# A change to a kernel

A Trainium2 kernel in raw Bass. Each change is traced through the code before it is run; then its result is given, and at the end why.

## The inputs

From the reference program:

~~~python
D_MODEL = 1024
BATCH = 1
SEQ = 2048
DEPTH = 1
GRID_W = 64
CTX_LEN = 256
MIX_W = D_MODEL
HEAD_DIM = 64
GDN_W = MIX_W // 2
HGRN_W = MIX_W - GDN_W
GDN_HEADS = GDN_W // HEAD_DIM
HGRN_HEADS = HGRN_W // HEAD_DIM
CONV_W = 3
CHUNK = 64
D_FF = 4 * D_MODEL
N_MOD = 6
EPS = 1e-6
LB_FLOOR = 1e-30
IN_SIZES = (3 * GDN_W, GDN_W, 4 * GDN_HEADS, HGRN_W, HGRN_W, HGRN_W, HGRN_W, HGRN_W)
N_IN = 4 * GDN_W + 4 * GDN_HEADS + 5 * HGRN_W
kernel_name = 'hybrid_gdn_hgrn2_prefix_dit'
_drawn_inputs = setup_inputs
def setup_inputs(seed: int = 0) -> dict:
    key = jax.random.key(seed)
    ks = jax.random.split(key, 20)
    nrm = lambda k, shape, s: jax.random.normal(k, shape, jnp.float32) * s
    x = nrm(ks[0], (BATCH, SEQ, D_MODEL), 1.0)
    c = nrm(ks[1], (BATCH, D_MODEL), 1.0)
    ctx = nrm(ks[2], (BATCH, CTX_LEN, D_MODEL), 1.0)
    c_ctx = nrm(ks[3], (D_MODEL,), 1.0)
    w_mod = nrm(ks[4], (DEPTH, D_MODEL, N_MOD * D_MODEL), D_MODEL ** -0.5)
    b_mod = nrm(ks[5], (DEPTH, N_MOD * D_MODEL), 0.02)
    norm1_g = 1.0 + nrm(ks[6], (DEPTH, D_MODEL), 0.05)
    norm2_g = 1.0 + nrm(ks[7], (DEPTH, D_MODEL), 0.05)
    w_in = nrm(ks[8], (DEPTH, D_MODEL, N_IN), D_MODEL ** -0.5)
    conv_w = nrm(ks[9], (DEPTH, CONV_W, 3 * GDN_W), CONV_W ** -0.5)
    a_log = jnp.log(jax.random.uniform(ks[10], (DEPTH, 2, GDN_HEADS), jnp.float32, 1.0, 16.0))
    dt_bias = jnp.log(jnp.expm1(jax.random.uniform(ks[11], (DEPTH, 2, GDN_HEADS), jnp.float32, 1e-3, 1e-1)))
    gdn_norm_g = 1.0 + nrm(ks[12], (DEPTH, HEAD_DIM), 0.05)
    hgrn_norm_g = 1.0 + nrm(ks[13], (DEPTH, HEAD_DIM), 0.05)
    lb_logits = nrm(ks[14], (DEPTH, 2, HGRN_W), 0.5)
    w_out = nrm(ks[15], (DEPTH, MIX_W, D_MODEL), MIX_W ** -0.5)
    w_mlp1 = nrm(ks[16], (DEPTH, D_MODEL, D_FF), D_MODEL ** -0.5)
    w_mlp2 = nrm(ks[17], (DEPTH, D_FF, D_MODEL), D_FF ** -0.5)
    final_g = 1.0 + nrm(ks[18], (D_MODEL,), 0.05)
    return {'x': x, 'c': c, 'ctx': ctx, 'c_ctx': c_ctx, 'w_mod': w_mod, 'b_mod': b_mod,
            'norm1_g': norm1_g, 'norm2_g': norm2_g, 'w_in': w_in, 'conv_w': conv_w,
            'a_log': a_log, 'dt_bias': dt_bias, 'gdn_norm_g': gdn_norm_g, 'hgrn_norm_g': hgrn_norm_g,
            'lb_logits': lb_logits, 'w_out': w_out, 'w_mlp1': w_mlp1, 'w_mlp2': w_mlp2, 'final_g': final_g}
def setup_inputs(seed=0):
    import zlib
    import numpy as np
    out = dict(_drawn_inputs(seed))
    spreads = {}
    factors = {'ctx': 6.992, 'c_ctx': 5.646, 'gdn_norm_g': 3.738, 'hgrn_norm_g': 4.815}
    for name, (base, spread) in spreads.items():
        noise = np.random.default_rng([zlib.crc32(name.encode()), seed]).standard_normal(out[name].shape)
        drawn = base * np.exp(spread * noise) if base else spread * noise
        out[name] = __import__('jax').numpy.asarray(drawn.astype(out[name].dtype))
    for name, factor in factors.items():
        out[name] = (out[name] * factor).astype(out[name].dtype)
    return out
~~~

## The kernel

This version passes the check below. Parts that the changes do not touch are left out, as marked.

~~~python
from contextlib import ExitStack
import numpy as np
import concourse.bass as bass
from concourse import mybir
from concourse.alu_op_type import AluOpType as ALU
F32 = mybir.dt.float32
F32R = mybir.dt.float32r
I32 = mybir.dt.int32
ACT = mybir.ActivationFunctionType
AX_X = mybir.AxisListType.X
ds = bass.ds
P = 128
D = 1024
KT = D // P
SEQ, CTX = 2048, 256
TOK = CTX + SEQ
HD = 64
HEADS = 8
# ... lines 19 to 21 left out
CH = 64
NCH = TOK // CH
CCH = CTX // CH
SPOS = CTX + SEQ + CTX
C2 = 128
NL2, NC2 = SEQ // C2, CTX // C2
FF = 4 * D
FT = FF // P
TB = 512
# ... lines 31 to 33 left out
V_BMOD, V_G1, V_G2, V_GF, V_CONV, V_LB, V_GDN, V_HGRN, V_END = 0, 48, 56, 64, 72, 108, 116, 117, 118
K_ID, K_ONE, K_BD = 0, 1, 2
K_INCL, K_EYE, K_L1T, K_LV, K_SEL, K_LAST = 3, 4, 5, 6, 16, 18
K_PAIR = 20
# ... lines 38 to 44 stand in the diff
    m = np.zeros((K_END, P, P), np.float32)
    half = r // CH == c // CH
# ... lines 47 to 52 stand in the diff
    m[K_L1T] = (u // 2 == w // 2) & np.where(back, u > w, u < w)
    for k, s in enumerate((2, 4, 8, 16, 32)):
        blk = u // (2 * s) == w // (2 * s)
        ul, wl = u // s % 2 == 0, w // s % 2 == 0
        m[K_LV + 2 * k] = blk & ul & ~wl
        m[K_LV + 2 * k + 1] = blk & ~ul & wl
    m[K_SEL] = half & (r % CH == CH - 1)
    m[K_SEL + 1] = half & (r % CH == 0)
    m[K_LAST] = r == np.where(back, P - 1, CH - 1)
    m[K_LAST + 1] = r == np.where(back, CH, 0)
    for k in range(7):
        m[K_PAIR + k] = (r >> k + 1 == c >> k + 1) & (r >> k != c >> k)
    for x in range(2):
        m[K_PICK, x * HD:(x + 1) * HD, 2 * (NW_SUM - 1) + x] = 1
        for b in range(NW_SUM):
            m[K_SPREAD + b, 2 * b + x, x * HD:(x + 1) * HD] = 1
# ... lines 69 to 75 left out
def phase_front(nc, e):
# ... lines 77 to 80 left out
    with nc.cleanup_on_exit(), ExitStack() as ctx:
        def sb(n, s, dt=F32):
            return ctx.enter_context(nc.sbuf_tensor(n, s, dt))
        def sem(n):
            return nc.alloc_semaphore(name="n_" + n)
# ... lines 86 to 110 left out
        sq_act, sq_dve, root, inv, diag_ready, bc_ready = (
            sem("sq_a"), sem("sq_d"), sem("root"), sem("inv"), sem("diag"), sem("bc"))
# ... lines 113 to 119 left out
        with nc.Block() as block:
            @block.sync
            def _(sp):
                sp.dma_start(crow[0:8, :], e.c.rearrange("o (r n) -> (o r) n", n=P)).then_inc(crow_in, 16)
                sp.dma_start(crow[8:16, :], e.c_ctx.rearrange("(r n) -> r n", n=P)).then_inc(crow_in, 16)
                sp.dma_start(e.cst[:, :, :], e.consts[:, 0:3, :]).then_inc(const_in, 16)
# ... lines 126 to 159 left out
            def _(pe):
# ... lines 161 to 176 left out
                def spread(b):
                    pe.wait_ge(diag_ready, b + 1)
                    if b >= 2:
                        pe.wait_ge(u_ready, 8 * (b - 1))
                    for a in range(BLOCKS[b][0]):
                        last = nc.tensor.matmul(mp[:, b % 2, a * P:(a + 1) * P], e.ones, diag[:, a, :], start=True, stop=True)
                    last.then_inc(bc_ready, 1)
# ... lines 184 to 200 left out
                spread(0)
                for k in range(3, KT):
                    turn(0, k)
                for b in range(1, 1 + NB):
                    turn(b, 0)
                    spread(b)
# ... lines 207 to 209 left out
            def _(act):
# ... lines 211 to 228 left out
                def square(b, a):
                    t = T0[b] + a
                    tile_in(act, b, a)
                    n = sq_counts(b - 1)[0] if b else 0
                    if n + a:
                        act.wait_ge(sq_act, n + a)
                    nc.scalar.activation(junk[:, :].rearrange("p (i t) -> p i t", t=TB), x_tile(b, a), ACT.Square,
                                         accum_out=ss[:, t:t + 1]).then_inc(sq_act, 1)
                def roots(b):
# ... lines 238 to 241 left out
                    nc.scalar.activation(rs[:, t:t + n], ss[:, t:t + n], ACT.Sqrt, bias=e.eps[:, :], scale=1.0 / D).then_inc(root, 1)
# ... lines 243 to 254 left out
                for a in range(2):
                    square(0, a)
                roots(0)
                for a in range(3):
                    square(1, a)
# ... lines 260 to 262 left out
                for b in range(1 + NB):
                    for k in range(KT + 1):
# ... lines 265 to 268 left out
                        if 1 <= b < NB and 3 <= k < 6:
                            square(b + 1, k - 3)
# ... lines 271 to 273 left out
            def _(dve):
# ... lines 275 to 282 left out
                dve.reciprocal(tmp[:, :], tmp2[:, :]).then_inc(chain, 1)
# ... lines 284 to 294 left out
                def square(b):
                    t = T0[b] + 3
                    tile_in(dve, b, 3)
                    if b > 1:
                        dve.wait_ge(mrow_act, 1)
                        dve.wait_ge(mrow_dve, 1)
                        dve.wait_ge(sq_dve, b - 1)
                    nc.vector.scalar_tensor_tensor(mp[:, 2:4, :] if b > 1 else ur[:, 0:2, :], x_tile(b, 3), 1.0, x_tile(b, 3), ALU.mult, ALU.mult,
                                                   accum_out=ss[:, t:t + 1]).then_inc(sq_dve, 1)
                def inverse(b):
                    t, n = T0[b], BLOCKS[b][0]
                    dve.wait_ge(root, b + 1)
                    dve.reciprocal(rs[:, t:t + n], rs[:, t:t + n]).then_inc(inv, 1)
                    dve.wait_ge(inv, b + 1)
                    if b:
                        dve.wait_ge(bc_ready, b)
                    for a in range(n):
                        last = dve.tensor_scalar(diag[:, a, :], e.ident, rs[:, t + a:t + a + 1], None, ALU.mult)
                    last.then_inc(diag_ready, 1)
# ... lines 314 to 333 left out
                inverse(0)
                square(1)
# ... lines 336 to 348 left out
                for b in range(1 + NB):
                    for k in range(KT + 1):
# ... lines 351 to 354 left out
                        if b == 0 and k == 2:
                            inverse(1)
                        if 1 <= b < NB and k == 4:
                            square(b + 1)
                        if 1 <= b < NB and k == 7:
                            inverse(b + 1)
# ... lines 361 to 365 left out
def phase_project(nc, e):
    with ExitStack() as ctx:
        def sb(n, s, dt=F32):
            return ctx.enter_context(nc.sbuf_tensor(n, s, dt))
        def sem(n):
            return ctx.enter_context(nc.semaphore(n))
        raw = e.p_raw
        whi = sb("p_whi", [P, 2, KT, P], F32R)
# ... lines 374 to 380 stand in the diff
        mw, macc = sb("p_mw", [P, 2, TB]), sb("p_macc", [P, TB])
        w_in = e.p_w_in
        mw_in = [sem("p_mw_in0"), sem("p_mw_in1")]
        m_part, m_acc, m_sums = sem("p_m_part"), sem("p_m_acc"), sem("p_m_sums")
# ... lines 385 to 389 left out
        act_y, sq_ready, ss_done, root_ready, inv_ready, mul_done = (
# ... lines 391 to 397 left out
        def blocks_of(has_ctx):
            out = [(0, CTX, 0, 1, None)] if has_ctx else []
            return out + [(b + 1, TB, CTX + TB * b, CTX + 2 + TB * b, b) for b in range(NB)]
        FULL = blocks_of(True)
# ... lines 402 to 407 stand in the diff
        def bank_read(m, j):
            return group_no(m, (0, 2, 3, 4, 4)[j])
        def tap(m, w):
            return e.cols[:, V_CONV + w * QKV + m:V_CONV + w * QKV + m + 1]
        class Count:
            pass
        def walk(one_kind):
            b = Count()
            b.tile, b.group, b.out, b.ready, b.acty, b.par, b.mul = 1 + QKV, 5 + 5 * QKV, 64 * QKV // 2, QKV // 2, 5 * QKV, 0, 5 * QK
# ... lines 417 to 428 left out
        def dst_of(kind, i, u):
            t = i * 2 + u
            if kind in ("ga", "gb"):
                s = e.sga if kind == "ga" else e.sgb
                return [(s[ds(t, 1), :, :], yrow[u][:, 0:SEQ])]
            if kind == "hq":
                return [(e.shq[ds(t, 1), :, :], yrow[u][:, 0:SEQ])]
            if kind == "hv":
                return [(e.shv[ds(t, 1), :, :], yrow[u][:, :])]
            d = 0 if kind == "hff" else 1
            out = []
            for s, row in ((e.shf, yrow[u]), (e.shk, srow)):
                for h in range(2):
                    out.append((s[ds(t * 2 + h, 1), d * HD:(d + 1) * HD, :], row[h * HD:(h + 1) * HD, :]))
            return out
# ... lines 444 to 449 stand in the diff
                    sp.wait_ge(w_lo, m + 2)
                    sp.dma_start(raw[:, (m + 1) % 2], win[:, :, (m + 2) * P:(m + 3) * P]).then_inc(w_in[(m + 1) % 2], 16)
                def store_ab(dst, rows, src, d):
                    dst = dst.rearrange("c h t -> h c t")
                    for q in range(4):
                        r = src[32 * q + rows:32 * q + rows + HEADS, :].rearrange("h (c t) -> h c t", t=CH)
                        n = TB // CH
# ... lines 457 to 467 left out
                def store(m):
                    y = yrow[m % 2]
                    sp.wait_ge(y_ready[m % 2], m // 2 + 1)
                    k, t = divmod(m, TILES)
                    for h in range(2):
                        d = e.skqv[t % 2 * HD:(t % 2 + 1) * HD, :, t // 2 * 2 + (1, 0, 2)[k] * PAIRS + h, :]
                        r = y[h * HD:(h + 1) * HD, :].rearrange("p (c t) -> p c t", t=CH)
# ... lines 475 to 499 left out
            def _(pe):
                def group(q, blk, m):
                    bank, n, _, _, _ = blk
                    for k in range(KT):
                        for j, (w, h) in enumerate(((whi, e.h_hi), (whi, e.h_lo), (wlo, e.h_hi))):
                            last = nc.tensor.matmul(pg[0:m, bank, 0:n], w[:, q, k, 0:m], h[bank][:, k, :],
                                                    start=(k == 0 and j == 0), stop=(k == KT - 1 and j == 2))
                    last.then_inc(group_full, 1)
                def narrow():
                    steps = [(0, lambda q: slice(CH * q, CH * q + CH), lambda q: 0), (None, lambda q: slice(0, TB), lambda q: q + 1)]
                    for first, cols_of, bank_of in steps:
                        for k in range(KT):
                            for half in (e.h_hi, e.h_lo):
                                for q in range(4):
                                    bank, c = bank_of(q), cols_of(q)
                                    last = nc.tensor.matmul(pg[32 * q:32 * q + AB_W, bank, c], raw[:, 0, k, 0:AB_W],
                                                            half[bank][:, k, c].bitcast(F32),
                                                            start=(k == 0 and half is e.h_hi), stop=(k == KT - 1 and half is e.h_lo))
                                    if first is None and k == KT - 1 and half is e.h_lo:
                                        last.then_inc(group_full, 1)
                        if first is not None:
# ... lines 521 to 533 stand in the diff
                    for s in range(TB // P):
                        last = nc.tensor.matmul(modps[:, c * 4 + s:c * 4 + s + 1], macc[:, s * P:(s + 1) * P],
                                                e.ones[:, 0:1], start=True, stop=True)
                    last.then_inc(m_sums, 1)
                for m in range(QKV):
                    pe.wait_ge(w_lo, m + 2)
# ... lines 540 to 555 stand in the diff
                    bl = blocks_of(has)
                    n = len(bl)
                    late = 1 if kind == "ga" else 0
                    with pe.Fori(0, TILES // 2) as i:
# ... lines 560 to 597 left out
            def _(act):
# ... lines 599 to 605 left out
                for j, (bank, _, _, _, lat) in enumerate(FULL):
                    act.wait_ge(group_full, j + 1)
                    for q in (range(4) if lat is None else (lat,)):
                        r = slice(32 * q, 32 * q + 32)
                        src = pg[r, bank, CH * q:CH * (q + 1)] if lat is None else pg[r, bank, :]
                        to = slice(TB, AL) if lat is None else slice(0, TB)
# ... lines 612 to 623 left out
                def begin(m, j):
                    bank, w, at, _, _ = FULL[j]
                    act.wait_ge(group_full, group_no(m, j))
                    if j == 0:
                        if m == 1:
                            act.wait_ge(ab_out, 16 * 32)
                        elif m:
                            act.wait_ge(y_out[m % 2], 64 * (m // 2))
                    nc.scalar.activation(yrow[m % 2][:, at:at + w], pg[:, bank, 0:w], ACT.Copy, scale=tap(m, 1)).then_inc(begun, 1)
                def silu(m, j):
                    _, w, at, _, _ = FULL[j]
# ... lines 635 to 682 stand in the diff
                def one_kind(kind, col, has, b):
                    bl = blocks_of(has)
                    n = len(bl)
                    with act.Fori(0, TILES // 2) as i:
                        for u in range(2):
# ... lines 688 to 692 left out
                            for j, (bank, w, at, _, lat) in enumerate(bl):
# ... lines 694 to 699 left out
                                src = pg[:, bank, 0:w]
                                base = 0 if has else CTX
                                if lat is not None and kind in ("hq", "hff", "hfb", "hv"):
                                    src = src.rearrange("p (r c) -> p r c", c=GRID_W)
                                    def put(row, back=kind == "hfb"):
                                        v = row[:, CTX - base:CTX - base + SEQ]
# ... lines 706 to 711 left out
                                last = nc.scalar.activation(put(yrow[u]), src, f)
                                if kind in ("hff", "hfb"):
                                    last = nc.scalar.activation(put(srow), src, ACT.Sigmoid, scale=-1.0)
                                last.then_inc(group_free, 1)
                            act.wait_ge(group_free, i * (2 * n) + (b.group + (u + 1) * n))
                            act.sem_inc(act_y, n)
# ... lines 718 to 721 left out
            def _(dve):
# ... lines 723 to 737 left out
                def gate_scans():
                    g, z = ab_g, ab_m
                    dve.wait_ge(ab_d, 3)
                    dve.memset(z, 1.0).then_inc(ab_d, 1)
                    dve.wait_ge(ab_d, 4)
                    dve.memset(z[:, 0:AL:CH], 0.0).then_inc(ab_d, 1)
                    dve.wait_ge(ab_d, 5)
                    dve.tensor_tensor_scan(ab_c, z, g, 0.0, ALU.mult, ALU.add).then_inc(ab_d, 1)
                    dve.wait_ge(ab_d, 6)
                    dve.memset(z[:, 0:AL:CH], 1.0).then_inc(ab_d, 1)
                    dve.memset(z[:, CH - 1:AL:CH], 0.0).then_inc(ab_d, 1)
                    dve.wait_ge(ab_d, 8)
                    dve.tensor_tensor_scan(g[:, ::-1], z[:, ::-1], g[:, ::-1], 0.0, ALU.mult, ALU.add).then_inc(ab_d, 1)
                def conv(m, j):
                    _, w, at, _, _ = FULL[j]
                    y, s = yrow[m % 2], 5 * m + j
                    c = j * TB
                    lo, hi = (1 if j < 2 else 0), (w - 1 if j in (0, 4) else w)
                    dve.wait_ge(begun, s + 1)
                    dve.scalar_tensor_tensor(y[:, at + lo:at + w], pgf[:, c + lo - 1:c + w - 1], tap(m, 0), y[:, at + lo:at + w],
                                             ALU.mult, ALU.add).then_inc(conv_a, 1)
                    dve.wait_ge(conv_a, s + 1)
                    if 1 <= j < 4:
# ... lines 761 to 800 stand in the diff
                            t = b.tile + u
                            split((t + 1) % 2, i * 2 + (t + 2))
                            tile = i * 2 + u
                            if kind in ("hff", "hfb"):
# ... lines 805 to 808 left out
                                dve.wait_ge(act_y, i * 10 + (b.acty + 5 * u + 5))
                                dve.tensor_scalar(yrow[u][:, :], yrow[u][:, :], par[:, 0:1], par[:, 1:2], ALU.mult, ALU.add).then_inc(mul_done, 1)
                                dve.tensor_scalar(srow[:, :], srow[:, :], par[:, 0:1], None, ALU.mult).then_inc(mul_done, 1)
                                dve.wait_ge(mul_done, i * 4 + (b.mul + 2 * u + 2))
                                dve.sem_inc(y_ready[u], 1)
                            if kind == "hq":
                                dve.wait_ge(act_y, i * 8 + (b.acty + 4 * u + 4))
                                dve.tensor_scalar(yrow[u][:, 0:SEQ], yrow[u][:, 0:SEQ], float(HD) ** -0.5, None, ALU.mult).then_inc(mul_done, 1)
                                dve.wait_ge(mul_done, i * 2 + (b.mul + u + 1))
# ... lines 818 to 828 left out
def context_rows(eng, e, n):
    src = {"f": e.shf, "k": e.shk, "v": e.shv}[n]
    eng.dma_start(e.c_rows[n], src[:, :, 0:CTX].rearrange("h p t -> p h t")).then_inc(e.c_in[n], 16)
def context_scans(dve, e, first, end):
    f, sc = e.c_rows["f"], e.c_s
    one = e.ones[0:HD, 0:C2 - 1], e.ones[HD:P, 0:C2 - 1]
# ... lines 835 to 838 left out
        last = dve.tensor_tensor_scan(sc[HD:P, h, a + 1:b], f[HD:P, h, a:b - 1], one[1], 1.0, ALU.mult, ALU.mult)
# ... lines 840 to 849 left out
def lane_rows(eng, e):
    lo, hi = slice(0, HD), slice(HD, P)
    for g in range(2):
        tok = g * C2
        ahead, back = CTX + tok, CTX + SEQ - C2 - tok
# ... lines 855 to 861 left out
def phase_gdn(nc, e):
    with nc.cleanup_on_exit(), ExitStack() as ctx:
        def sb(n, s, dt=F32):
            return ctx.enter_context(nc.sbuf_tensor(n, s, dt))
        def sem(n):
            return nc.alloc_semaphore(name=n)
        W = [2, PAIRS, CH]
# ... lines 869 to 872 left out
        kqa, kvb, qb = sb("g_kqa", [P, 2, 2, PAIRS, CH]), sb("g_kvb", [P, 2, 2, PAIRS, CH]), sb("g_qb", [P, *W])
# ... lines 874 to 920 left out
        def halves(h):
            return slice(h * HD, (h + 1) * HD)
# ... lines 923 to 945 left out
        with nc.Block() as block:
            @block.sync
            def _(sp):
                prime(sp, o_out)
                def load_rows(i, n):
                    for g in range(2):
                        v = e.sgam[g][ds(chunks(i, n)[g], 1)].rearrange("c (a h) t -> h c a t", h=2)
                        for h in range(2):
                            sp.dma_start(grow[h * HD:(h + 1) * HD, g:g + 1],
                                         v[h].unsqueeze(0).to_broadcast([HD, 1, PAIRS, CH])).then_inc(grow_in, 16)
# ... lines 956 to 1016 left out
            def _(pe):
# ... lines 1018 to 1070 left out
                def inverse(t):
                    return lambda r, g, a: t[r, a % 2, 2 * g + a // 2, :]
                def part(t, first, second):
                    def view(r, y, a):
                        at = (first, second)[a // 2] + a % 2 * CH
                        return banks(t)[r, y, at:at + CH]
# ... lines 1077 to 1130 left out
                def body(i, n, a, c, pre):
                    m = n - 1
                    def product(l):
# ... lines 1134 to 1139 left out
                        turn(turned_at(pa, l), inverse(tt))
                        to_channels(straight(pa, l), tile(nn), inverse(tt)).then_inc(tx_done, 1)
# ... lines 1142 to 1146 left out
                    def late_product(l):
# ... lines 1148 to 1150 left out
                        turn(turned_at(pc, l), inverse(tt2))
                        to_channels(straight(pc, l), tile(nn2), inverse(tt2)).then_inc(tx2_done, 1)
# ... lines 1153 to 1184 left out
                    def tz():
                        pe.wait_ge(pred2_done, at(i, m, 3, 3))
                        pe.sem_inc(go, 1)
                        across(side(pb, 1), inverse(tt2), tile(z)).then_inc(tz_done, 1)
# ... lines 1189 to 1244 left out
            def _(act):
# ... lines 1246 to 1254 left out
                def first():
                    act.dma_start(msk[:, :, :], e.consts[:, K_INCL:K_PAIR + 1, :]).then_inc(const_in, 16)
# ... lines 1257 to 1262 left out
                    for d in range(2):
                        for h in range(2):
                            n = 2 * d + h
                            at_w = slice(2 * d + 1, 2 * d + 5, 3) if h else slice(2 * d, 2 * d + 6, 5)
# ... lines 1267 to 1517 left out
def phase_hgrn_context(nc, e):
    with ExitStack() as ctx:
        def sb(n, s, dt=F32):
            return ctx.enter_context(nc.sbuf_tensor(n, s, dt))
        def sem(n):
            return ctx.enter_context(nc.semaphore(n))
# ... lines 1524 to 1568 left out
def phase_hgrn_chunks(nc, e):
    with nc.cleanup_on_exit(), ExitStack() as ctx:
        def sb(n, s, dt=F32):
            return ctx.enter_context(nc.sbuf_tensor(n, s, dt))
        def sem(n):
            return nc.alloc_semaphore(name=n)
        def lanes(n, s):
            return [sb(f"b_{n}{g}", s) for g in range(2)]
        def turns(n, s, first=None):
# ... lines 1578 to 1592 left out
        py = ctx.enter_context(nc.psum_tensor("b_py", [P, PAIRS, C2], F32))
# ... lines 1594 to 1641 left out
        with nc.Block() as block:
            @block.sync
            def _(sp):
                lo, hi = slice(0, HD), slice(HD, P)
# ... lines 1646 to 1649 left out
                def place(g, i, m):
                    if i is None:
                        tok = (2 * m + g) * C2
                        return tok, CTX + tok, SEQ - C2 - tok
                    return (i * (4 * C2) + (2 * m + g) * C2, i * (4 * C2) + (CTX + (2 * m + g) * C2),
# ... lines 1655 to 1680 left out
                def f_back(g, i, m):
                    f_free(g, i, m)
                    sp.dma_start(fb[g][m % 2][hi], heads(e.shf, hi, place(g, i, m)[2] + CTX)).then_inc(f_in[g][m % 2], 16)
# ... lines 1684 to 1698 left out
                def k_back(g, i, m):
                    k_free(g, i, m)
                    sp.dma_start(ks[g][m % 2][hi], heads(e.shk, hi, place(g, i, m)[2] + CTX)).then_inc(k_in[g][m % 2], 16)
# ... lines 1702 to 1704 left out
                def first():
                    for x in range(2):
                        r = slice(x * HD, x * HD + HD)
                        sp.dma_start(msk[r], e.consts[r, K_PAIR:K_PAIR + NA, r]).then_inc(const_in, 16)
# ... lines 1709 to 1772 left out
            def _(pe):
                lo, hi = slice(0, HD), slice(HD, P)
# ... lines 1775 to 1829 left out
                def sums(g, i, m):
                    p = m % 2
                    pe.wait_ge(a_up[g], at(i, m, NA, NA))
                    pe.wait_ge(vt_ready[g], at(i, m, 1, 1))
                    pe.wait_ge(kt_ready[g], at(i, m, 1, 1))
                    pe.sem_inc(go, 1)
                    pz = px[:, :, :, :].rearrange("p x h d -> p x (h d)")
                    def values(t, cross):
                        for a in range(PAIRS):
                            for x in range(2):
                                k = slice(x * HD, x * HD + HD)
                                q = 1 - x if cross else x
                                for y in (lo, hi):
                                    last = nc.tensor.matmul(pz[y, q, a * HD:a * HD + HD], vt[g][p][k, a, y], t[k, 2 * a + (y == hi), :],
                                                            start=(a == 0 and not cross), stop=(a == PAIRS - 1 and cross))
                        return last
                    values(am[g][p], False).then_inc(o_half[g], 1)
                    pe.wait_ge(o_half[g], at(i, m, 1, 1))
                    pe.wait_ge(a_last[g], at(i, m, 1, 1))
                    pe.sem_inc(go, 1)
                    values(ax[g][p], True).then_inc(o_full[g], 1)
                    tail_space(pe, g, i, m, vt_ready, d_taken)
                    pe.sem_inc(go, 1)
                    new = py[:, :, :].rearrange("p a (y d) -> p (a y) d", y=2)
                    for h in range(HEADS):
                        r = slice(h % 2 * HD, h % 2 * HD + HD)
                        for x in range(2):
                            last = nc.tensor.matmul(new[x * HD:x * HD + HD, h, :], kdt[:, h, x, :], vt[g][p][:, h // 2, r],
                                                    start=True, stop=True)
                    last.then_inc(d_full[g], 1)
# ... lines 1860 to 1870 left out
                def body(i, j, a, c, pre):
                    for l in range(L2):
# ... lines 1873 to 1880 left out
                        if c and l in (1, 3):
                            sums(l // 2, i, j - 1)
# ... lines 1883 to 1888 left out
            def _(act):
                lo, hi = slice(0, HD), slice(HD, P)
# ... lines 1891 to 2005 left out
            def _(dve):
# ... lines 2007 to 2038 left out
                def tail(g, i, m):
# ... lines 2040 to 2042 left out
                    for r, slot in ((slice(0, HD), n), (slice(HD, P), back)):
# ... lines 2044 to 2046 left out
                def head(g, i, m):
# ... lines 2048 to 2053 left out
                    lo, hi = slice(0, HD), slice(HD, P)
# ... lines 2055 to 2070 left out
def phase_hgrn_states(nc, e):
    NS = NC2 + NL2
    with ExitStack() as ctx:
        def sb(n, s, dt=F32):
            return ctx.enter_context(nc.sbuf_tensor("s_" + n, s, dt))
        def sem(n):
            return ctx.enter_context(nc.semaphore("s_" + n))
        st = sb("st", [P, 4, NL2, HD])
        o, sq = sb("o", [P, 2, SEQ]), sb("sq", [P, SEQ])
        R = 2 * NW_SUM
        rt, gs = sb("rt", [R, 2, P]), sb("gs", [P, 1 + NL2, HEADS])
        yb, gb = sb("yb", [P, 2, SEQ]), sb("gb", [P, 2, SEQ])
        ps = ctx.enter_context(nc.psum_tensor("s_ps", [P, SEQ], F32))
        pn = ctx.enter_context(nc.psum_tensor("s_pn", [R, P], F32))
        bc = ctx.enter_context(nc.psum_tensor("s_bc", [P, 3, TB], F32))
        sb("apart", [P, 6 * P + R])
        G, at = TB // CH, nc.sbuf_base
        e.y_at = at
        qd = sb("qd", [P, 2, 2, SEQ])
        pick, spread = sb("pick", [P, 2 * R - 2]), sb("spread", [R, NW_SUM, P])
# ... lines 2091 to 2095 left out
        const_in, decays, scanned, ordered, full, o_sum, squared, normed, root, inv, spread_done, done, gated, gated_last = (
            sem(n) for n in ("const", "gs", "scan", "ord", "full", "o", "sqd", "nrm", "root", "inv", "bc", "done", "gated", "gated_last"))
        with nc.Block() as block:
            @block.sync
            def _(sp):
                sp.dma_start(pick[:, :], e.consts[:, K_PICK, 0:2 * R - 2]).then_inc(const_in, 16)
                sp.dma_start(spread[:, :, :], e.consts[0:R, K_SPREAD:K_SPREAD + NW_SUM, :]).then_inc(const_in, 16)
# ... lines 2103 to 2132 left out
            def _(pe):
# ... lines 2134 to 2143 left out
                def sums(a):
                    pe.wait_ge(squared, a + 1)
                    if a:
                        pe.wait_ge(root, a)
                    for b in range(NW_SUM):
                        k = 2 * (NW_SUM - 1 - b)
                        last = nc.tensor.matmul(pn[:, :], pick[:, k:k + R], sq[:, b * P:(b + 1) * P],
                                                start=(b == 0), stop=(b == NW_SUM - 1))
                    last.then_inc(normed, 1)
                def spreads(a, some):
                    pe.wait_ge(inv, a + 1)
                    for b in some:
# ... lines 2156 to 2158 left out
                        for k in range(TB // P):
                            last = nc.tensor.matmul(bc[:, n % 3, k * P:(k + 1) * P], spread[:, b * (TB // P) + k, :], rt[:, a % 2, :],
                                                    start=True, stop=True)
                        last.then_inc(spread_done, 1)
# ... lines 2163 to 2169 left out
                sums(0)
                outputs(2)
                sums(1)
# ... lines 2173 to 2176 left out
                sums(2)
                spreads(2, range(3))
                sums(3)
# ... lines 2180 to 2182 left out
            def _(act):
# ... lines 2184 to 2189 left out
                def square(a):
                    act.wait_ge(o_sum, a + 1)
                    if a:
                        act.wait_ge(normed, a)
                    nc.scalar.activation(sq[:, :], o[:, a % 2], ACT.Square).then_inc(squared, 1)
                def roots(a):
                    act.wait_ge(normed, a + 1)
                    if a >= 2:
                        act.wait_ge(spread_done, NB * (a - 1))
                    nc.scalar.activation(rt[:, a % 2, :], pn[:, :], ACT.Sqrt, bias=e.eps[0:R, :], scale=1.0 / HD).then_inc(root, 1)
# ... lines 2200 to 2204 left out
                square(0)
# ... lines 2206 to 2208 left out
                square(1)
                order(6)
                order(7)
                for a in range(1, PAIRS):
                    if a + 1 < PAIRS:
                        roots(a)
                        square(a + 1)
# ... lines 2216 to 2218 left out
            def _(dve):
# ... lines 2220 to 2233 left out
                def inverse(a):
                    dve.wait_ge(root, a + 1)
                    dve.reciprocal(rt[:, a % 2, :], rt[:, a % 2, :]).then_inc(inv, 1)
                def scale(a):
                    cols = TB // ROWS
                    for b in range(NB):
                        n = NB * a + b
                        dve.wait_ge(spread_done, n + 1)
# ... lines 2242 to 2253 left out
                inverse(0)
                scan(3)
                inverse(1)
                for a in range(PAIRS):
# ... lines 2258 to 2260 left out
                    if 1 <= a < PAIRS - 1:
                        inverse(a + 1)
# ... lines 2263 to 2318 left out
def phase_merge(nc, e):
    G = TB // CH
    with ExitStack() as ctx:
        def sb(n, s, dt=F32):
            return ctx.enter_context(nc.sbuf_tensor(n, s, dt))
        def sem(n):
            return ctx.enter_context(nc.semaphore(n))
        of = [e.y_of, sb("y_of1", [P, G, PAIRS, HD])]
# ... lines 2327 to 2339 left out
        added, squared, summed, root, inv, scaled, turned, gated = (
            sem("y_" + n) for n in ("add", "sq", "sum", "root", "inv", "scaled", "turned", "gated"))
# ... lines 2342 to 2345 left out
        with nc.Block() as block:
# ... lines 2347 to 2392 left out
            def _(act):
# ... lines 2394 to 2396 left out
                def square(b):
                    act.wait_ge(added, b + 1)
                    if b >= 1:
                        act.wait_ge(summed, b)
                    nc.scalar.activation(sq[:, :, :, :], of[b % 2][:, :, :, :], ACT.Square).then_inc(squared, 1)
                def roots(b):
                    act.wait_ge(summed, b + 1)
                    nc.scalar.activation(ms[:, :, :], ms[:, :, :], ACT.Sqrt, bias=e.eps[:, :], scale=1.0 / HD).then_inc(root, 1)
# ... lines 2405 to 2447 left out
            def _(dve):
# ... lines 2449 to 2467 left out
                def sums(b):
                    dve.wait_ge(squared, b + 1)
                    if b >= 1:
                        dve.wait_ge(scaled, b)
                    dve.tensor_reduce(ms[:, :, :], sq[:, :, :, :], AX_X, ALU.add).then_inc(summed, 1)
                def scale(b):
                    p = b % 2
                    dve.wait_ge(root, b + 1)
                    dve.reciprocal(ms[:, :, :], ms[:, :, :]).then_inc(inv, 1)
# ... lines 2477 to 2499 left out
def phase_out(nc, e):
    FC = FF // D
    with ExitStack() as ctx:
        def sb(n, s, dt=F32):
            return ctx.enter_context(nc.sbuf_tensor("o_" + n, s, dt))
        def sem(n):
            return ctx.enter_context(nc.semaphore("o_" + n))
# ... lines 2507 to 2515 left out
        bank = ctx.enter_context(nc.psum_tensor("o_pg", [P, 4, TB], F32))
# ... lines 2517 to 2526 left out
        x_added, sq_done, root, inv, scaled = sem("x_added"), sem("sq"), sem("root"), sem("inv"), sem("scaled")
# ... lines 2528 to 2581 left out
        with nc.Block() as block:
# ... lines 2583 to 2812 left out
            def _(act):
# ... lines 2814 to 2824 left out
                def take_p1(i):
# ... lines 2826 to 2829 left out
                    nc.scalar.activation(part[:, 0], bank[:, BX, :], ACT.Copy).then_inc(p1_ready, 1)
# ... lines 2831 to 2837 left out
                def rectify(i, k, src, to):
# ... lines 2839 to 2841 left out
                    nc.scalar.activation(to, to, ACT.Square).then_inc(f_ready, 1)
                def f_unit(i, q):
                    t = f_tile(i)
                    if q == 2:
                        act.wait_ge(product, 7 * i + 3)
                        f_free(act, i)
                        nc.scalar.activation(t[:, 0, 0], quarter(bank[:, BX, :]), ACT.Relu).then_inc(c11_act, 1)
                        act.wait_ge(c11_act, i - M1 + 1)
                        nc.scalar.activation(t[:, 0, 0], t[:, 0, 0], ACT.Square).then_inc(f_ready, 1)
# ... lines 2851 to 2854 left out
                def squares(i):
# ... lines 2856 to 2859 left out
                    act.wait_ge(root, norm_no(i))
# ... lines 2861 to 2865 left out
                def roots(i):
# ... lines 2867 to 2870 left out
                    nc.scalar.activation(rs[:, :], ss[:, :], ACT.Sqrt, bias=e.eps[:, :], scale=1.0 / D).then_inc(root, 1)
# ... lines 2872 to 2932 left out
            def _(dve):
# ... lines 2934 to 2947 left out
                def combine(i, q):
                    dve.wait_ge(product, 7 * i + q + 1)
                    if q == 1:
# ... lines 2951 to 2955 left out
                        dve.tensor_tensor(place(i, "u2"), like(i, bank[:, BY, :]), like(i, part[:, 0]), ALU.add).then_inc(u2_ready, 1)
                    if q == 2 and is_x(i):
                        x_got(dve, i)
                        t = x_tile(i)[:, 0, 0:TB]
                        dve.tensor_tensor(t, bank[:, BX, :], t, ALU.add).then_inc(c11_dve, 1)
                    if q == 3:
                        dve.tensor_tensor(place(i, "u3"), like(i, bank[:, BY, :]), like(i, part[:, 0]), ALU.add).then_inc(u3_ready, 1)
                    if q == 4:
                        dve.wait_ge(u3_ready, i + 1)
                        dve.tensor_tensor(place(i, "c22"), like(i, bank[:, BV, :]), place(i, "u3"), ALU.add).then_inc(c22_ready, 1)
                    if q == 5:
                        dve.wait_ge(c22_ready, i + 1)
                        dve.tensor_tensor(place(i, "c21"), like(i, bank[:, BZ, :]), place(i, "u3"), ALU.add).then_inc(c21_ready, 1)
                    if q == 6:
                        dve.wait_ge(u2_ready, i + 1)
                        dve.tensor_tensor(place(i, "c12"), like(i, bank[:, BV, :]), place(i, "u2"), ALU.add).then_inc(c12_ready, 1)
# ... lines 2972 to 2977 left out
                def inverse(i):
                    n = i if i < M1 else NW + i - (N - NW)
                    dve.wait_ge(root, n + 1)
                    dve.reciprocal(rs[:, :], rs[:, :]).then_inc(inv, 1)
# ... lines 2982 to 3021 left out
def program(nc, a):
# ... lines 3023 to 3027 left out
    e.w_out, e.w_mlp1, e.w_mlp2, e.consts, e.out = (a[n] for n in ("w_out", "w_mlp1", "w_mlp2", "consts", "out"))
    with ExitStack() as ctx:
        def dram(n, s):
            return nc.dram_tensor("scr_" + n, s, F32, kind="Internal").ap()
        def sb(n, s, dt=F32):
            return ctx.enter_context(nc.sbuf_tensor(n, s, dt))
# ... lines 3034 to 3044 left out
        e.ident, e.ones, e.onebd = e.cst[:, K_ID, :], e.cst[:, K_ONE, :], e.cst[:, K_BD, :]
# ... lines 3046 to 3080 left out
~~~

## The check

Each version is built for the chip and then run in the instruction-level simulator with its race detector on. The run must end, and the outputs must be finite and agree with the reference within bounds. A version can fail by a data race, a semaphore race, a deadlock, NaN or inf, wrong values, a read of memory that it has not written, or a refusal by the build. The simulator fills memory that was never written with NaN and refuses most reads of bytes that still belong to an earlier tile. The race detector takes semaphore waits and drains, with what follows from them, as order. Queue order serves between TensorE's matmuls and transposes, except in the row-tile case below; on another engine it does not order a compute instruction's write after an earlier compute instruction's read, whatever the distance. It also counts as data races, when nothing orders them, two engines on one PSUM bank and 32-partition quadrant, reads included; two matmuls from different row tiles of one tiling mode into one bank and quadrant; and two Pool instructions in which different Q7 cores both read or both write the same 16 partitions, the cores being counted from each operand's start partition. A wait on an engine's compute instruction covers its earlier compute instructions. Most reads of SBUF or PSUM bytes last written under another tensor's name are refused, padding included.

## Change 1, to the kernel above

~~~diff
--- before.py
+++ after.py
@@ -38,7 +38,8 @@
 K_PICK = K_PAIR + 7
 K_SPREAD = K_PICK + 1
 NW_SUM = SEQ // P
-K_END = K_SPREAD + NW_SUM
+K_FAN = K_SPREAD + NW_SUM
+K_END = K_FAN + 1
 def constants():
     r = np.arange(P)[:, None]
     c = np.arange(P)[None, :]
@@ -47,6 +48,7 @@
     m[K_ID] = r == c
     m[K_ONE] = 1
     m[K_BD] = half
+    m[K_FAN] = (r % 32 == 0) & (c < HD) | (r % 32 == 16) & (c >= HD)
     u, w, back = r % CH, c % CH, c // CH == 1
     m[K_INCL] = np.where(back, u >= w, u <= w)
     m[K_EYE] = np.where(u == w, -1, 0)
@@ -374,7 +376,7 @@
         wlo = sb("p_wlo", [P, 2, KT, P], F32R)
         yrow = [sb("p_y%d" % u, [P, TOK]) for u in range(2)]
         srow = sb("p_s", [P, TOK])
-        rt = sb("p_rt", [P, 2, TB])
+        fan = sb("p_fan", [P, P])
         par = sb("p_par", [P, 4])
         pg = ctx.enter_context(nc.psum_tensor("p_pg", [P, 5, 512], F32))
         pn = ctx.enter_context(nc.psum_tensor("p_pn", [P, 3, 512], F32))
@@ -402,6 +404,9 @@
         QKV, QK = 3 * TILES, 2 * TILES
         pgf = pg[:, :, :].rearrange("p b t -> p (b t)")
         AL = TB + CTX // 4
+        rt = sb("p_rt", [P, AL])
+        fan_in, spread_done, pair_done = sem("p_fan_in"), sem("p_spread"), sem("p_pair")
+        pick = e.onebd[:, HD - 16:HD + 16]
         ab_y, ab_g, ab_m, ab_c = (yrow[1][:, x * AL:(x + 1) * AL] for x in range(4))
         def group_no(m, j):
             return 5 + 5 * m + j + 1
@@ -444,6 +449,7 @@
         with nc.Block() as block:
             @block.sync
             def _(sp):
+                sp.dma_start(fan[:, :], e.consts[:, K_FAN, :]).then_inc(fan_in, 16)
                 sp.wait_ge(group_full, 5)
                 sp.dma_start(raw[:, 0], win[:, :, P:2 * P]).then_inc(w_in[0], 16)
                 def load(m):
@@ -521,13 +527,34 @@
                             last.then_inc(group_full, 1)
                 pe.wait_ge(w_in[0], 16)
                 narrow()
-                def sums(m, j):
-                    s = 5 * m + j
-                    pe.wait_ge(sq_ready, s + 1)
-                    if s >= 3:
-                        pe.wait_ge(root_ready, s - 2)
-                    _, w, at, _, _ = FULL[j]
-                    nc.tensor.matmul(pn[:, s % 3, 0:w], e.onebd, srow[:, at:at + w], start=True, stop=True).then_inc(ss_done, 1)
+                def sums(m):
+                    pe.wait_ge(sq_ready, 5 * m + 5)
+                    if m:
+                        pe.wait_ge(mul_done, 5 * m)
+                    for q in range(4):
+                        nc.tensor.matmul(pn[32 * q:32 * q + 32, 0, :], pick, srow[:, CTX + TB * q:CTX + TB * (q + 1)], start=True, stop=True)
+                    for q in range(4):
+                        last = nc.tensor.matmul(pn[32 * q:32 * q + 32, 1, 0:CH], pick, srow[:, CH * q:CH * (q + 1)], start=True, stop=True)
+                    last.then_inc(ss_done, 1)
+                def spread(m, first):
+                    pe.wait_ge(inv_ready, m + 1)
+                    if first:
+                        pe.wait_ge(fan_in, 16)
+                        for q in range(3):
+                            r = slice(32 * q, 32 * q + 32)
+                            last = nc.tensor.matmul(pn[:, q, :], fan[r, :], rt[r, 0:TB], start=True, stop=True)
+                    else:
+                        pe.wait_ge(mul_done, 5 * m + 3)
+                        for q in range(4):
+                            if q == 2:
+                                pe.wait_ge(pair_done, m + 1)
+                            r = slice(32 * q, 32 * q + 32)
+                            last = nc.tensor.matmul(pn[:, 1 + q % 2, CH * (q // 2):CH * (q // 2 + 1)], fan[r, :], rt[r, TB:AL],
+                                                    start=True, stop=True)
+                            if q == 1:
+                                last.then_inc(pair_done, 1)
+                                nc.tensor.matmul(pn[:, 0, :], fan[96:P, :], rt[96:P, 0:TB], start=True, stop=True)
+                    last.then_inc(spread_done, 1)
                 def mod_sums(c, released):
                     pe.wait_ge(m_acc, c + 1)
                     pe.wait_ge(group_free, released)
@@ -540,16 +567,11 @@
                     for j, blk in enumerate(FULL):
                         pe.wait_ge(group_free, bank_read(m - 1, j) if m else j + 1)
                         group((m + 1) % 2, blk, P)
-                        if j == 0 and 1 <= m <= QK:
-                            sums(m - 1, 3)
-                        if j == 1 and 1 <= m <= QK:
-                            sums(m - 1, 4)
-                        if j == 1 and m < QK:
-                            sums(m, 0)
-                        if j == 3 and m < QK:
-                            sums(m, 1)
-                        if j == 4 and m < QK:
-                            sums(m, 2)
+                        if 1 <= m <= QK:
+                            if j == 1:
+                                sums(m - 1)
+                            if j >= 3:
+                                spread(m - 1, j == 3)
                     if m % TILES == TILES - 1:
                         mod_sums(m // TILES, group_no(m, 0))
                 def one_kind(kind, col, has, b):
@@ -635,48 +657,40 @@
                     y = yrow[m % 2][:, at:at + w]
                     act.wait_ge(group_free, group_no(m, j))
                     nc.scalar.activation(y, y, ACT.Silu).then_inc(act_y, 1)
-                    if m < QK:
-                        act.wait_ge(act_y, 5 * m + j + 1)
-                        if m:
-                            act.wait_ge(ss_done, 5 * (m - 1) + j + 1)
-                        nc.scalar.activation(srow[:, at:at + w], y, ACT.Square).then_inc(sq_ready, 1)
-                def root(m, j):
-                    s = 5 * m + j
-                    w = FULL[j][1]
-                    act.wait_ge(ss_done, s + 1)
-                    if s >= 2:
-                        act.wait_ge(mul_done, s - 1)
+                def square(m, j):
+                    _, w, at, _, _ = FULL[j]
+                    act.wait_ge(act_y, 5 * m + j + 1)
+                    if m and j == 0:
+                        act.wait_ge(ss_done, m)
+                    nc.scalar.activation(srow[:, at:at + w], yrow[m % 2][:, at:at + w], ACT.Square).then_inc(sq_ready, 1)
+                def root(m):
+                    act.wait_ge(ss_done, m + 1)
+                    if m:
+                        act.wait_ge(spread_done, 2 * m)
                     f = float(HD) if m < TILES else 1.0
-                    nc.scalar.activation(rt[:, s % 2, 0:w], pn[:, s % 3, 0:w], ACT.Sqrt,
+                    nc.scalar.activation(rt[:, :], pn[:, 0:2, :].rearrange("p b t -> p (b t)")[:, 0:AL], ACT.Sqrt,
                                          bias=(e.eps64 if m < TILES else e.eps)[:, :], scale=f).then_inc(root_ready, 1)
                 for m in range(QKV):
                     if m == 0:
                         begin(0, 0)
                         silu(0, 0)
+                        square(0, 0)
                         gate_logs()
                     split(m % 2, 16 * ((m + 2) // 2 + 1), group_no(m, 0) - 1)
                     if m:
                         begin(m, 0)
-                    if 1 <= m <= QK:
-                        root(m - 1, 3)
-                    if m:
                         silu(m, 0)
                     begin(m, 1)
                     if 1 <= m <= QK:
-                        root(m - 1, 4)
-                    if m < QK:
-                        root(m, 0)
-                    begin(m, 2)
-                    silu(m, 1)
-                    begin(m, 3)
-                    silu(m, 2)
-                    if m < QK:
-                        root(m, 1)
-                    begin(m, 4)
-                    if m < QK:
-                        root(m, 2)
-                    silu(m, 3)
-                    silu(m, 4)
+                        root(m - 1)
+                    if 1 <= m < QK:
+                        square(m, 0)
+                    for j in range(1, 5):
+                        if j < 4:
+                            begin(m, j + 1)
+                        silu(m, j)
+                        if m < QK:
+                            square(m, j)
                     if m >= QK:
                         act.wait_ge(act_y, 5 * m + 5)
                         act.sem_inc(y_ready[m % 2], 1)
@@ -761,40 +775,42 @@
                         dve.wait_ge(begun, s + 2)
                     dve.scalar_tensor_tensor(y[:, at:at + hi], pgf[:, c + 1:c + 1 + hi], tap(m, 2), y[:, at:at + hi],
                                              ALU.mult, ALU.add).then_inc(group_free, 1)
-                def norm(m, j):
+                def inverse(m):
+                    dve.wait_ge(root_ready, m + 1)
+                    dve.reciprocal(rt[:, :], rt[:, :]).then_inc(inv_ready, 1)
+                def norm(m, j, bank, wave):
                     _, w, at, _, _ = FULL[j]
-                    y, s = yrow[m % 2][:, at:at + w], 5 * m + j
-                    r = rt[:, s % 2, 0:w]
-                    dve.wait_ge(root_ready, s + 1)
-                    dve.reciprocal(r, r).then_inc(inv_ready, 1)
-                    dve.wait_ge(inv_ready, s + 1)
-                    dve.tensor_tensor(y, y, r, ALU.mult).then_inc(mul_done, 1)
+                    y = yrow[m % 2][:, at:at + w]
+                    dve.wait_ge(spread_done, 2 * m + wave)
+                    dve.tensor_tensor(y, y, pn[:, bank, 0:w], ALU.mult).then_inc(mul_done, 1)
+                def norm_context(m):
+                    y = yrow[m % 2][:, 0:CTX].rearrange("p (i b t) -> p b i t", i=2, b=2)
+                    dve.wait_ge(spread_done, 2 * m + 2)
+                    dve.tensor_tensor(y, y, pn[:, 1:3, 0:2 * CH].rearrange("p b (i t) -> p b i t", i=2), ALU.mult).then_inc(mul_done, 1)
                 for m in range(QKV):
+                    before = 1 <= m <= QK
                     if m == 0:
                         conv(0, 0)
                         gate_rows()
                     split(m % 2, m + 3)
                     if m:
                         conv(m, 0)
-                    if 1 <= m <= QK:
-                        norm(m - 1, 3)
-                        norm(m - 1, 4)
+                    if before:
+                        inverse(m - 1)
+                    conv(m, 1)
+                    if m == 0:
+                        gate_scans()
+                    conv(m, 2)
+                    if before:
+                        for q in range(3):
+                            norm(m - 1, q + 1, q, 1)
+                    conv(m, 3)
+                    if before:
+                        norm(m - 1, 4, 0, 2)
+                        norm_context(m - 1)
                         dve.wait_ge(mul_done, 5 * m)
                         dve.sem_inc(y_ready[(m - 1) % 2], 1)
-                    if m == 0:
-                        conv(0, 1)
-                        gate_scans()
-                    if m < QK:
-                        norm(m, 0)
-                    if m:
-                        conv(m, 1)
-                    conv(m, 2)
-                    if m < QK:
-                        norm(m, 1)
-                    conv(m, 3)
                     conv(m, 4)
-                    if m < QK:
-                        norm(m, 2)
                 def one_kind(kind, col, has, b):
                     with dve.Fori(0, TILES // 2) as i:
                         for u in range(2):
~~~

### Trace

1. Hunks in order.
- `K_FAN` is added after `K_SPREAD`, and `K_END` grows by one.
- `m[K_FAN]`: rows with r%32==0 carry ones in columns 0..63, rows with r%32==16 in columns 64..127.
- `rt [P,2,TB]` gives way to `fan [P,P]`.
- New `rt [P,AL]` with AL=576, semaphores `fan_in`, `spread_done`, `pair_done`, and `pick = e.onebd[:, 48:80]`.
- SP loads `fan` and adds 16 to `fan_in`.
- PE: `sums(m)` writes `pn` banks 0 and 1 by quadrant, and `spread(m, first)` writes `pn` banks 0..2 from row slices.
- PE loop: `sums` at j=1, `spread` at j=3 and j=4.
- ACT: `square` is split out of `silu`, and there is one `root` per m.
- DVE: `inverse` and `norm_context` are new, `norm` is rewritten, and the order changes.

2. Values. With `K_BD` block-diagonal, `pick` columns 0..15 sum partitions 0..63 and columns 16..31 sum partitions 64..127. Quadrant q of bank 0 holds latent block q. Quadrant q of bank 1, columns 0:64, holds context tokens 64q..64q+63. `root` reads flat columns 0:576, all written on 128 partitions. `fan[r,:]` takes row 32q for outputs 0..63 and row 32q+16 for outputs 64..127. FULL[q+1] has at = CTX+TB·q, provided the loop unpacking `_, w, at, _, _` matches `blocks_of`, which yields width TB and start `CTX + TB * b`. So `norm(m-1, q+1, q, 1)` pairs block q with bank q, and `norm(m-1,4,0,2)` pairs block 3 with `fan[96:P]` into bank 0. Context token i·128+b·64+t belongs to q=2i+b. It is written to bank 1+q%2 = 1+b at column 64·i, exactly the view `"p b (i t) -> p b i t"`. The pairing is right.

3. Legality. Output starts 0/32/64/96 are the column tiles that the Trainium skill, "TensorE: Matmul & The Clock Gate", allows. The passing `narrow` already writes `pg[32*q:...]` for q up to 3. `fan[r]` and `rt[r]` start on the same partition. Each `tensor_tensor` has one PSUM input. `fan` is written by DMA and waited on with `pe.wait_ge(fan_in, 16)` in `spread(0, True)`, ahead of every later use in PE order. SBUF changes by +512 +2304 −4096 bytes per partition, so it shrinks.

4. Counts, with TILES=4, QK=8, QKV=12. `sq_ready` gains 5 per m<8, `ss_done`, `root_ready`, `inv_ready` and `pair_done` gain 1, `spread_done` gains 2, and `mul_done` gains 3+1+1=5. The total 40 matches `b.mul = 5 * QK`. `act_y` stays at 5 per m. `pair_done` comes from the q=1 matmul and `spread_done` from the q=3 matmul, so no instruction carries two increments.

5. Do two row tiles meet in a bank without a wait? In `spread(m, True)` rows 0, 32, 64 go to banks 0, 1, 2, all distinct. In `spread(m, False)` the wait `mul_done >= 5m+3` follows DVE `norm`s that waited `spread_done >= 2m+1`, so all first-wave matmuls and DVE reads of banks 0..2 are complete. Then q=0 (row 0) writes bank 1, q=1 (row 32) writes bank 2 and raises `pair_done`, and row 96 writes bank 0. After `pe.wait_ge(pair_done, m + 1)`, q=2 (row 64) writes bank 1 and q=3 (row 96) writes bank 2. The wait on the q=1 matmul covers q=0 as the earlier instruction. The bank 0 matmul is alone in its bank, and `spread_done` from q=3 covers it. Each matmul has start and stop set, so the second `first_mm` in bank 1 clears bits only, and columns 0:64 keep their data.

6. `pn` across engines. `sums(m)` waits `mul_done >= 5m`, which is `norm_context(m-1)`, the last DVE reader, itself behind `spread_done >= 2m`. `root(m)` waits `ss_done >= m+1`. `spread(m, True)` waits `inv_ready >= m+1`, which follows `root_ready`, so the ACT read is over. `norm(m,4,0,2)` waits 2m+2. For m=7: sums waits 35, spread waits `inv_ready` 8, then `mul_done` 38 and `pair_done` 8. After that, any reuse of `pn` or the placement of `modps` lies in lines left out.

7. `rt`. `root(m)` overwrites it after `spread_done >= 2m`, the last PE read, which follows `inverse(m-1)`. The reciprocal runs in place on sqrt(f·sum+eps), which is positive and finite.

8. `srow`. `square(m,0)` waits `ss_done >= m`, so both parts of `sums(m-1)` have read it. `square(m,1..4)` come later in the ACT stream, behind that wait. For m=0 `square(0,0)` directly follows `silu(0,0)` as before. The last `sums(7)` is waited for by `root(7)` at m=8, before any `one_kind` write to `srow` on ACT.

9. `yrow`. `norm(m-1,·)` writes after `spread_done` ← `inv_ready` ← `root_ready` ← `ss_done` ← `sq_ready >= 5m`, so every silu and square read of that row is done. `y_ready[(m-1)%2]` rises after `mul_done >= 5m`. Can DVE and ACT increments of `y_ready` mix? For parity 0, DVE raises it for m=0,2,4,6, reaching 4 at iteration 7, and ACT raises it for m=8 after `begin(8,0)` waited `y_out[0] >= 256`, that is `store(6)`. For parity 1, DVE raises it for 7 in iteration 8, and `begin(9,0)` waits `y_out[1] >= 256`, that is `store(7)`. Both are ordered.

10. Deadlock, iteration m=1. PE group j waits `group_free >= group_no(0, (0,2,3,4,4)[j])`, met in DVE iteration 0. The PE runs group 0, group 1, then `sums(0)`, which needs `sq_ready` 5 from ACT iteration 0. ACT runs begin(1,0), silu(1,0) (needs conv(1,0)), begin(1,1), root(0). DVE runs conv(1,0), then inverse(0), which needs root(0), which needs only groups 0, 1 and `sums(0)`. conv(1,1) needs begin(1,2), so group 2. The PE issues groups 2 and 3, then `spread(0,True)`. conv(1,2) needs begin(1,3), which needs silu(1,1) ahead of it and group 3, both available. The three norms give `mul_done` 3. Group 4 precedes `spread(0,False)`, so begin(1,4) for conv(1,3) is met. No cycle forms.

11. m=2 and later. begin(2,0) needs `store(0)`, released by `y_ready[0]` in DVE iteration 1 after conv(1,3), which depends on no iteration-2 work. SP ordering of `load` against `store` is left out. `load(m)` waits `w_lo >= m+2`. The DVE `split(m%2, m+3)` opens iteration m, and the release moves from after conv(m,0) to after conv(m,3) of the same iteration, so it stays between the same two splits. `mod_sums` at m=3 waits `group_free >= group_no(3,0)`, met by conv(3,0). At m=8 `sums(7)`, `root(7)` and the norms run with no squares, and m=9..11 carry none of the new work.

12. Weighing. No count, pairing or ordering fault appears in the printed lines. The riskiest new access is the row-64 and row-96 writes into banks 1 and 2 after row-0 and row-32 writes, closed by `pe.wait_ge(pair_done, m + 1)`. The remaining risks are builder acceptance of row tile 96 and the unseen users of `pn`. The forecast is a pass.

Verdict before the run: it passes the check (chance of passing: 77 in 100).

### Result

The version passed the check. It also gave the right result on a Trainium2 chip.

## Why change 1 passed

A near version failed with a data race:

~~~text
PsumBankConflict: PSUM bank conflict (core 0): PE WRITE(p_pn) and the earlier PE WRITE(p_pn) both use PSUM bank 6, partitions 0-31, and nothing orders them: the earlier instruction is PE instruction #593 and engine PE is only synchronized with PE instructions through #567. PSUM collision: two Tensor Engine matmuls from different row tiles (stationary operands at SBUF partitions 0 and 32, tiling mode 32x128) write the same PSUM bank quadrant (partitions 0-127 and 0-127) without ordering. The PE array runs different row tiles of one tiling mode concurrently; on trn2 this is NRT error 1004 (PSUM_COLLISION) at 4 or more fp32 columns per matmul and silently wrong sums at 1-2 columns.
[cut]
~~~

From that version to this one:

~~~diff
--- before.py
+++ after.py
@@ -406,5 +406,5 @@
         AL = TB + CTX // 4
         rt = sb("p_rt", [P, AL])
-        fan_in, spread_done = sem("p_fan_in"), sem("p_spread")
+        fan_in, spread_done, pair_done = sem("p_fan_in"), sem("p_spread"), sem("p_pair")
         pick = e.onebd[:, HD - 16:HD + 16]
         ab_y, ab_g, ab_m, ab_c = (yrow[1][:, x * AL:(x + 1) * AL] for x in range(4))
@@ -545,9 +545,14 @@
                             last = nc.tensor.matmul(pn[:, q, :], fan[r, :], rt[r, 0:TB], start=True, stop=True)
                     else:
-                        pe.wait_ge(mul_done, 5 * m + 2)
-                        nc.tensor.matmul(pn[:, 0, :], fan[96:P, :], rt[96:P, 0:TB], start=True, stop=True)
+                        pe.wait_ge(mul_done, 5 * m + 3)
                         for q in range(4):
+                            if q == 2:
+                                pe.wait_ge(pair_done, m + 1)
                             r = slice(32 * q, 32 * q + 32)
-                            last = nc.tensor.matmul(pn[:, 1, CH * q:CH * (q + 1)], fan[r, :], rt[r, TB:AL], start=True, stop=True)
+                            last = nc.tensor.matmul(pn[:, 1 + q % 2, CH * (q // 2):CH * (q // 2 + 1)], fan[r, :], rt[r, TB:AL],
+                                                    start=True, stop=True)
+                            if q == 1:
+                                last.then_inc(pair_done, 1)
+                                nc.tensor.matmul(pn[:, 0, :], fan[96:P, :], rt[96:P, 0:TB], start=True, stop=True)
                     last.then_inc(spread_done, 1)
                 def mod_sums(c, released):
@@ -779,4 +784,8 @@
                     dve.wait_ge(spread_done, 2 * m + wave)
                     dve.tensor_tensor(y, y, pn[:, bank, 0:w], ALU.mult).then_inc(mul_done, 1)
+                def norm_context(m):
+                    y = yrow[m % 2][:, 0:CTX].rearrange("p (i b t) -> p b i t", i=2, b=2)
+                    dve.wait_ge(spread_done, 2 * m + 2)
+                    dve.tensor_tensor(y, y, pn[:, 1:3, 0:2 * CH].rearrange("p b (i t) -> p b i t", i=2), ALU.mult).then_inc(mul_done, 1)
                 for m in range(QKV):
                     before = 1 <= m <= QK
@@ -799,5 +808,5 @@
                     if before:
                         norm(m - 1, 4, 0, 2)
-                        norm(m - 1, 0, 1, 2)
+                        norm_context(m - 1)
                         dve.wait_ge(mul_done, 5 * m)
                         dve.sem_inc(y_ready[(m - 1) % 2], 1)
~~~

The tightest place is the second wave, `spread(m, False)`. Four context matmuls take stationary operands `fan[r, :]` at partitions 0, 32, 64 and 96, so they are four row tiles, each writing all 128 partitions. The deciding rule is stated in the check, the message and the Trainium skill, "PSUM — Partial Sum Buffer": different row tiles of one tiling mode may not write one bank and quadrant unordered, and PE queue order does not order them.

The near version wrote all four into `pn[:, 1, CH * q:CH * (q + 1)]` with no wait. The message names stationary operands at partitions 0 and 32, likely q=0 and q=1, in bank 6, likely `pn` bank 1 after the five banks of `pg`.

This version sends q=0 and q=1 to banks 1 and 2, and `fan[96:P, :]` alone to bank 0. `pe.wait_ge(pair_done, m + 1)` holds q=2 and q=3 until q=1 and the earlier q=0 are complete. Bank 2 is now rewritten, so the wait rises to `5 * m + 3`, covering the third `norm`, its reader; `5 * m + 2` with this layout is not run. `norm_context` reads token 128·i+64·b+t from bank 1+b, column 64·i, matching q=2i+b. In `narrow`, every matmul takes `raw[:, 0, k, 0:AB_W]`, one row tile, so queue order suffices there.

The trace in hindsight. Step 5 decided it: it listed the row tile and bank of each matmul and closed the reuse of banks 1 and 2 with `pe.wait_ge(pair_done, m + 1)`, the wait that the near version lacks.

TILES=4 in step 4 is not printed; it follows from QKV=12, the 36 conv columns over three taps. The sums in step 4 and the parity-0 count in step 9 assume unprinted parts add nothing unexpected. Steps 6 and 11 rested on left-out lines (`modps`, later users of `pn`, SP order of `load` and `store`). The pass settles these and the build's acceptance of row tile 96; the chip run gave the right result.

To carry over. When a change slices the stationary operand by 32 partitions so that matmuls become different row tiles, list each matmul's start partition and PSUM bank. Any two row tiles of one tiling mode sharing a bank and quadrant need a semaphore wait that covers the earlier matmul, or an explicit drain, between them, and a bank newly rewritten needs the wait count raised to cover its last reader.
